# PEER feed-forward phase: PSUM pool for the norm transposes, layout of the gate evacuation, and two pacing constants

A Trainium2 kernel in Tile, reviewed for correctness before it was run.

## The reference

~~~python
import math
import jax, jax.numpy as jnp
from jax import lax
import numpy as np
D_MODEL = 1024
BATCH = 1
SEQ = 256
DEPTH = 2
GROUP_WIDTH = D_MODEL // 4
N_GROUPS = 5
MIX_WIDTH = N_GROUPS * GROUP_WIDTH
POOL_WINDOWS = (2, 4, 8, 16)
POOL_CH = GROUP_WIDTH // len(POOL_WINDOWS)
CONV_WIDTH = 31
SHORT_CONV_WIDTH = 3
DIFF_HEADS = 4
DIFF_HEAD_DIM = GROUP_WIDTH // (2 * DIFF_HEADS)
MEM_HEADS = 4
MEM_HEAD_DIM = GROUP_WIDTH // MEM_HEADS
N_MEM = 256
Q_BLOCK = 128
PEER_HEADS = 8
PEER_N_KEYS = 128
PEER_N_EXPERTS = PEER_N_KEYS * PEER_N_KEYS
PEER_TOPK = 16
PEER_QUERY_DIM = 256
PEER_HALF = PEER_QUERY_DIM // 2
PEER_CHUNK = 128
EPS = 1e-6
IN_COLS = 10 * GROUP_WIDTH
IN_SPLITS = (GROUP_WIDTH, 3 * GROUP_WIDTH, 6 * GROUP_WIDTH, 9 * GROUP_WIDTH)
kernel_name = 'hybrid_parallel_groups_peer_encoder'
def rmsnorm(x, g):
    xf = x.astype(jnp.float32)
    xf = xf * lax.rsqrt(jnp.mean(xf * xf, axis=-1, keepdims=True) + EPS)
    return xf.astype(x.dtype) * g
def layernorm(x, g, b):
    xf = x.astype(jnp.float32)
    mu = jnp.mean(xf, axis=-1, keepdims=True)
    var = jnp.mean(jnp.square(xf - mu), axis=-1, keepdims=True)
    return ((xf - mu) * lax.rsqrt(var + EPS)).astype(x.dtype) * g + b
def depthwise_conv(x, w):
    k = w.shape[0]
    pad = k // 2
    return lax.conv_general_dilated(x, w[:, None, :].astype(x.dtype), (1,), [(pad, pad)],
                                    dimension_numbers=('NWC', 'WIO', 'NWC'),
                                    feature_group_count=x.shape[-1])
def alibi_slopes(n):
    return 2.0 ** (-8.0 * jnp.arange(1, n + 1, dtype=jnp.float32) / n)
def pool_mixer(u, w, scale):
    b, s, _ = u.shape
    cs = jnp.concatenate([jnp.zeros((b, 1, GROUP_WIDTH), jnp.float32),
                          jnp.cumsum(u.astype(jnp.float32), axis=1)], axis=1)
    t = jnp.arange(s)
    outs = []
    for gi, win in enumerate(POOL_WINDOWS):
        lo = jnp.clip(t - win // 2, 0, s)
        hi = jnp.clip(t + win // 2, 0, s)
        csg = cs[:, :, gi * POOL_CH:(gi + 1) * POOL_CH]
        outs.append((csg[:, hi] - csg[:, lo]) / (hi - lo).astype(jnp.float32)[None, :, None])
    pooled = jnp.concatenate(outs, axis=-1).astype(u.dtype) - u
    y = jnp.einsum('bsgc,gcd->bsgd', pooled.reshape(b, s, len(POOL_WINDOWS), POOL_CH), w)
    return y.reshape(b, s, GROUP_WIDTH) * scale
def conformer_conv(u, dw, ln_g, ln_b, pw):
    a, gate = jnp.split(u, 2, axis=-1)
    h = a * jax.nn.sigmoid(gate)
    h = depthwise_conv(h, dw)
    h = jax.nn.silu(layernorm(h, ln_g, ln_b))
    return h @ pw
def diff_attention(u, qk_g, lam_p, subln_g, layer_idx):
    b, s, _ = u.shape
    q, k, v = jnp.split(u, 3, axis=-1)
    q = rmsnorm(q.reshape(b, s, 2, DIFF_HEADS, DIFF_HEAD_DIM), qk_g[0])
    k = rmsnorm(k.reshape(b, s, 2, DIFF_HEADS, DIFF_HEAD_DIM), qk_g[1])
    v = v.reshape(b, s, DIFF_HEADS, 2 * DIFF_HEAD_DIM)
    lam_init = 0.8 - 0.6 * math.exp(-0.3 * layer_idx)
    lp = lam_p.astype(jnp.float32)
    lam = jnp.exp(jnp.sum(lp[0] * lp[1])) - jnp.exp(jnp.sum(lp[2] * lp[3])) + lam_init
    slopes = alibi_slopes(DIFF_HEADS)
    scale = DIFF_HEAD_DIM ** -0.5
    nb = s // Q_BLOCK
    qb = q.reshape(b, nb, Q_BLOCK, 2, DIFF_HEADS, DIFF_HEAD_DIM).transpose(1, 0, 2, 3, 4, 5)
    starts = jnp.arange(nb, dtype=jnp.int32) * Q_BLOCK
    kpos = jnp.arange(s, dtype=jnp.int32)
    def block(args):
        qblk, start = args
        sc = jnp.einsum('bqjhd,bkjhd->bjhqk', qblk, k).astype(jnp.float32) * scale
        qpos = start + jnp.arange(Q_BLOCK, dtype=jnp.int32)
        dist = jnp.abs(qpos[:, None] - kpos[None, :]).astype(jnp.float32)
        sc = sc - slopes[:, None, None] * dist
        p = jax.nn.softmax(sc, axis=-1)
        a = p[:, 0] - lam * p[:, 1]
        return jnp.einsum('bhqk,bkhe->bqhe', a.astype(v.dtype), v)
    o = lax.map(block, (qb, starts))
    o = o.transpose(1, 0, 2, 3, 4).reshape(b, s, DIFF_HEADS, 2 * DIFF_HEAD_DIM)
    o = rmsnorm(o, subln_g) * (1.0 - lam_init)
    return o.reshape(b, s, GROUP_WIDTH)
def short_conv(u, w):
    h, bg, cg = jnp.split(u, 3, axis=-1)
    return bg * depthwise_conv(cg * h, w)
def memory_attention(u, mem, mem_g, w_kv, qk_g):
    b, s, _ = u.shape
    m = mem.shape[1]
    kv = rmsnorm(mem, mem_g) @ w_kv
    k, v = jnp.split(kv, 2, axis=-1)
    q = rmsnorm(u.reshape(b, s, MEM_HEADS, MEM_HEAD_DIM), qk_g[0])
    k = rmsnorm(k.reshape(b, m, MEM_HEADS, MEM_HEAD_DIM), qk_g[1])
    v = v.reshape(b, m, MEM_HEADS, MEM_HEAD_DIM)
    sc = jnp.einsum('bshd,bmhd->bhsm', q, k).astype(jnp.float32) * (MEM_HEAD_DIM ** -0.5)
    p = jax.nn.softmax(sc, axis=-1).astype(v.dtype)
    return jnp.einsum('bhsm,bmhe->bshe', p, v).reshape(b, s, GROUP_WIDTH)
def peer_ffn(xn, wq, subkeys, u_tab, v_tab):
    b, s, d = xn.shape
    q = (xn @ wq).reshape(b, s, PEER_HEADS, 2, PEER_HALF)
    sc = jnp.einsum('bshjc,hjkc->bshjk', q, subkeys).astype(jnp.float32)
    top_s, top_i = lax.top_k(sc, PEER_TOPK)
    cand = (top_s[..., 0, :, None] + top_s[..., 1, None, :]).reshape(b, s, PEER_HEADS, PEER_TOPK * PEER_TOPK)
    best, ci = lax.top_k(cand, PEER_TOPK)
    i1 = jnp.take_along_axis(top_i[..., 0, :], ci // PEER_TOPK, axis=-1)
    i2 = jnp.take_along_axis(top_i[..., 1, :], ci % PEER_TOPK, axis=-1)
    idx = i1 * PEER_N_KEYS + i2
    g = jax.nn.softmax(best, axis=-1)
    t = b * s
    nc = t // PEER_CHUNK
    idx_c = idx.reshape(nc, PEER_CHUNK, PEER_HEADS * PEER_TOPK)
    g_c = g.reshape(nc, PEER_CHUNK, PEER_HEADS * PEER_TOPK)
    x_c = xn.reshape(nc, PEER_CHUNK, d)
    def chunk(args):
        ic, gc, xc = args
        act = jax.nn.gelu(jnp.einsum('ckd,cd->ck', u_tab[ic], xc), approximate=False)
        return jnp.einsum('ck,ckd->cd', (gc * act).astype(v_tab.dtype), v_tab[ic])
    return lax.map(chunk, (idx_c, g_c, x_c)).reshape(b, s, d)
def setup_inputs(seed: int = 0) -> dict:
    key = jax.random.key(seed)
    ks = jax.random.split(key, 24)
    f32 = jnp.float32
    nrm = lambda k, shape, sc: jax.random.normal(k, shape, f32) * sc
    gain = lambda k, shape: 1.0 + 0.02 * jax.random.normal(k, shape, f32)
    L = DEPTH
    return {
        'x': nrm(ks[0], (BATCH, SEQ, D_MODEL), 1.0),
        'mem': nrm(ks[1], (BATCH, N_MEM, D_MODEL), 1.0),
        'norm_mix': gain(ks[2], (L, D_MODEL)),
        'w_in': nrm(ks[3], (L, D_MODEL, IN_COLS), D_MODEL ** -0.5),
        'pool_w': nrm(ks[4], (L, len(POOL_WINDOWS), POOL_CH, POOL_CH), POOL_CH ** -0.5),
        'pool_scale': 1.0 + 0.1 * jax.random.normal(ks[5], (L, GROUP_WIDTH), f32),
        'conv_dw': nrm(ks[6], (L, CONV_WIDTH, GROUP_WIDTH), CONV_WIDTH ** -0.5),
        'conv_ln_g': gain(ks[7], (L, GROUP_WIDTH)),
        'conv_ln_b': nrm(ks[8], (L, GROUP_WIDTH), 0.02),
        'conv_pw': nrm(ks[9], (L, GROUP_WIDTH, GROUP_WIDTH), GROUP_WIDTH ** -0.5),
        'diff_qk_norm': gain(ks[10], (L, 2, DIFF_HEAD_DIM)),
        'diff_lambda': nrm(ks[11], (L, 4, DIFF_HEAD_DIM), 0.1),
        'diff_subln': gain(ks[12], (L, 2 * DIFF_HEAD_DIM)),
        'sconv_w': nrm(ks[13], (L, SHORT_CONV_WIDTH, GROUP_WIDTH), SHORT_CONV_WIDTH ** -0.5),
        'mem_norm': gain(ks[14], (L, D_MODEL)),
        'w_mem_kv': nrm(ks[15], (L, D_MODEL, 2 * GROUP_WIDTH), D_MODEL ** -0.5),
        'mem_qk_norm': gain(ks[16], (L, 2, MEM_HEAD_DIM)),
        'group_norm': gain(ks[17], (L, MIX_WIDTH)),
        'w_out': nrm(ks[18], (L, MIX_WIDTH, D_MODEL), MIX_WIDTH ** -0.5),
        'norm_ffn': gain(ks[19], (L, D_MODEL)),
        'peer_wq': nrm(ks[20], (L, D_MODEL, PEER_HEADS * PEER_QUERY_DIM), D_MODEL ** -0.5),
        'peer_subkeys': nrm(ks[21], (L, PEER_HEADS, 2, PEER_N_KEYS, PEER_HALF), PEER_HALF ** -0.5),
        'peer_u': nrm(ks[22], (L, PEER_N_EXPERTS, D_MODEL), D_MODEL ** -0.5),
        'peer_v': nrm(ks[23], (L, PEER_N_EXPERTS, D_MODEL), 0.1),
    }
def reference(x, mem, norm_mix, w_in, pool_w, pool_scale, conv_dw, conv_ln_g, conv_ln_b, conv_pw,
              diff_qk_norm, diff_lambda, diff_subln, sconv_w, mem_norm, w_mem_kv, mem_qk_norm,
              group_norm, w_out, norm_ffn, peer_wq, peer_subkeys, peer_u, peer_v):
    b, s, _ = x.shape
    for l in range(DEPTH):
        xn = rmsnorm(x, norm_mix[l])
        proj = xn @ w_in[l]
        u_pool, u_conv, u_diff, u_sc, u_mem = jnp.split(proj, IN_SPLITS, axis=-1)
        y_pool = pool_mixer(u_pool, pool_w[l], pool_scale[l])
        y_conv = conformer_conv(u_conv, conv_dw[l], conv_ln_g[l], conv_ln_b[l], conv_pw[l])
        y_diff = diff_attention(u_diff, diff_qk_norm[l], diff_lambda[l], diff_subln[l], l)
        y_sc = short_conv(u_sc, sconv_w[l])
        y_mem = memory_attention(u_mem, mem, mem_norm[l], w_mem_kv[l], mem_qk_norm[l])
        cat = jnp.stack([y_pool, y_conv, y_diff, y_sc, y_mem], axis=2)
        cat = rmsnorm(cat, group_norm[l].reshape(N_GROUPS, GROUP_WIDTH)).reshape(b, s, MIX_WIDTH)
        x = x + cat @ w_out[l]
        x = x + peer_ffn(rmsnorm(x, norm_ffn[l]), peer_wq[l], peer_subkeys[l], peer_u[l], peer_v[l])
    return x
_drawn_inputs = setup_inputs
def setup_inputs(seed=0):
    import zlib
    import numpy as np
    out = dict(_drawn_inputs(seed))
    spreads = {}
    factors = {'conv_ln_g': 4.754,
     'conv_ln_b': 5.908,
     'diff_qk_norm': 3.719,
     'diff_subln': 6.019,
     'mem_norm': 4.048,
     'mem_qk_norm': 4.144,
     'group_norm': 2.714,
     'norm_ffn': 7.435}
    for name, (base, spread) in spreads.items():
        noise = np.random.default_rng([zlib.crc32(name.encode()), seed]).standard_normal(out[name].shape)
        drawn = base * np.exp(spread * noise) if base else spread * noise
        out[name] = __import__('jax').numpy.asarray(drawn.astype(out[name].dtype))
    for name, factor in factors.items():
        out[name] = (out[name] * factor).astype(out[name].dtype)
    return out
~~~

## The kernel before

This version passed the check below.

Parts that the change does not touch are left out, as marked.

~~~python
import math
from contextlib import ExitStack, nullcontext
import numpy as np
import concourse.bass as bass
import concourse.tile as tile
from concourse import mybir
from concourse.masks import make_identity
F32 = mybir.dt.float32
F32R = mybir.dt.float32r
BF16 = mybir.dt.bfloat16
I32 = mybir.dt.int32
U32 = mybir.dt.uint32
AF = mybir.ActivationFunctionType
ALU = mybir.AluOpType
AX = mybir.AxisListType
PSUM = bass.MemoryType.PSUM
P = 128
T = 256
D = 1024
NC = D // P
NK = 128
EPS = 1e-6
CONV_W = 31
V_LAST = 1
SPLIT_AHEAD = 300
LIMIT = 3
DMA_U = (0, 124)
CAST_AHEAD = 6
LOW_AHEAD = 5
AFTER = 3
MEM_CHUNK = 2
FIRST = {0: 1, 1: 2}
B_Q = 1.3
B_R = 1.7
B_G = 1.9
GATE_COST = 2.5
U_FREE = 64
W_IN_PAIRS = {"pool": 0, "conv_a": 2, "gate": 4, "diff_q": 6, "diff_k": 8, "diff_v": 10,
              "sc_h": 12, "sc_bg": 14, "sc_cg": 16, "mem_q": 18}
MIX = dict(pairs=["conv_a", "gate", "mem_q", "diff_q", "diff_k", "diff_v", "pool", "sc_h", "sc_bg", "sc_cg"],
           groups=[4, 3, 0, 1, 2], budget=2.2, conv_pool=0, conv=2, qk=0.5, diff=0.5, mem=1.4, pool=1, sc=1,
           out_after={4: ("rb", "diff"), 6: ("ms", 2), 7: ("rb", 2)})
PAIR_LEN = [16 // (a + 1) for a in range(16)]
PAIR_OFF = [sum(PAIR_LEN[:a]) for a in range(16)]
NPAIR = sum(PAIR_LEN)
VEC = {}
_n = 0
for _name, _w in (("norm_mix", 8), ("norm_ffn", 8), ("mem_norm", 8), ("conv_dw", 62), ("ln_g", 2), ("ln_b", 2),
                  ("pool_scale", 2), ("sconv_w", 6), ("group_norm", 10), ("dq", 1), ("dk", 1), ("subln", 1),
                  ("mq", 1), ("mk", 1), ("lam", 128)):
    VEC[_name] = (_n, _n + _w)
    _n += _w
NVEC = _n
class Stream:
    def __init__(self, tc, raw_pool, hl_pool, sources, ahead, split_ahead):
        self.tc, self.nc, self.raw_pool, self.hl_pool, self.sources = tc, tc.nc, raw_pool, hl_pool, sources
        self.ahead, self.split_ahead = ahead, split_ahead
        self.raw, self.parts = {}, {}
        self.n_raw = self.n_parts = self.n_cast = self.n_low = self.pos = 0
        self.last_slot = -1
        self.limit = len(sources)
        self.after = ()
    def slots(self, n):
        tag, self.last_slot = ("d", n) if n % 3 == 2 else ("", self.last_slot)
        return [self.hl_pool.tile([P, D], F32R, name=name, tag=name + tag) for name in ("w_hi", "w_lo")]
    def fill(self, upto=None):
        end = len(self.sources)
        while self.n_raw < min(end, self.pos + self.ahead, upto or end):
            src, how = self.sources[self.n_raw]
            if how != "dma":
                t = self.raw_pool.tile([P, D], F32, name="w_raw")
                self.last_load = self.nc.sync.dma_start(t, src)
                self.raw[self.n_raw] = t
            self.n_raw += 1
        while self.n_parts < min(self.n_raw, self.pos + self.split_ahead, self.limit):
            n = self.n_parts
            self.n_parts += 1
            if self.sources[n][1] == "dma":
                continue
            r = self.raw.pop(n)
            with ExitStack() as ctx:
                ctx.enter_context(self.tc.high_priority(SPLIT_AHEAD))
                for ins in self.after:
                    ctx.enter_context(self.tc.issue_after(ins.ins))
                self.after = ()
                hi, lo = self.slots(n)
                self.nc.scalar.copy(hi, r)
                self.nc.vector.tensor_sub(lo, r, hi.bitcast(F32))
            self.parts[n] = (hi, lo)
        while self.n_cast < min(end, self.pos + CAST_AHEAD):
# ... lines 91 to 97 left out
            self.n_cast += 1
        while self.n_low < min(self.n_cast, self.pos + LOW_AHEAD):
            src, how = self.sources[self.n_low]
            if how == "dma":
# ... lines 102 to 114 left out
class Background:
# ... lines 116 to 120 left out
    def step(self):
        g = min(self.gens, key=lambda e: e[0])
        try:
            cost = next(g[2])
# ... lines 125 to 142 left out
def build(tc, x, mem, w_in, w_kv, w_out, wq, u_t, v_t, subk, pool_w, conv_pw, vec, dist, inv_count, ind, out, depth=2,
          dbg=None):
    nc = tc.nc
    V, A, G = nc.vector, nc.scalar, nc.gpsimd
# ... lines 147 to 149 left out
    for l in range(depth):
# ... lines 151 to 153 left out
        queue([wq[l, b] for b in range(16)])
        for i in range(NK):
            sources.append((u_t[l, i], "dma" if len(sources) % 3 == 2 and DMA_U[0] <= i < DMA_U[1] else ""))
        queue([v_t[l, i] for i in range(NK)])
    with (
        tc.tile_pool(name="const", bufs=1) as cp,
        tc.tile_pool(name="raw", bufs=3) as raw_pool,
        tc.tile_pool(name="hl", bufs=2) as hl_pool,
        tc.tile_pool(name="xn", bufs=1) as xp,
        tc.tile_pool(name="mm", bufs=2, space=PSUM) as mm,
        tc.tile_pool(name="acc", bufs=2, space=PSUM) as accp,
    ):
        xt = cp.tile([P, 2, D], F32, name="xt")
        mem_r = cp.tile([P, T], F32, name="mem_r")
        stream = Stream(tc, raw_pool, hl_pool, sources, 4, 3)
        ident = cp.tile([P, P], F32, name="ident")
        make_identity(nc, ident)
        def load_vecs(l):
            t = cp.tile([P, NVEC], F32, name="vecs", bufs=2)
            nc.sync.dma_start(t, vec[l])
            return t
        iota_f = cp.tile([P, NK], BF16, name="iota_f")
        G.iota(iota_f, pattern=[[1, NK]], base=0, channel_multiplier=0, allow_small_or_imprecise_dtypes=True)
        mhalf = cp.tile([P, 1], F32, name="mhalf")
        V.memset(mhalf, -0.5)
        warm = cp.tile([P, 1], F32, name="warm")
        A.activation(warm, mhalf, AF.Exp)
        def vv(name, src=None):
            a, b = VEC[name]
            return (vecs if src is None else src)[:, a:b]
# ... lines 184 to 189 left out
        def rms_transposed(pool, psum, src, xs, gain, hi, lo, in_hi=False):
            with tc.high_priority():
                for tt in range(2):
                    s = xs[:, tt, :]
                    ss = xp.tile([P, 2], F32, name="rn_ss", bufs=2)
                    for hf in range(2):
# ... lines 196 to 201 left out
                    ms = xp.tile([P, 1], F32, name="rn_ms", bufs=2)
                    V.tensor_scalar(ms, ss[:, 0:1], ss[:, 1:2], EPS, op0=ALU.add, op1=ALU.add)
                    rs = xp.tile([P, 1], F32, name="rn_rs", bufs=2)
# ... lines 205 to 207 left out
                for c in range(NC):
                    if c % 2 == 0:
                        ps = psum([P, 2, T], "ps_t")
                        for k in range(2):
                            for tt in range(2):
                                nc.tensor.transpose(ps[:, k, tt * P:(tt + 1) * P], xs[:, tt, (c + k) * P:(c + k + 1) * P],
                                                    ident)
                    pf = ps[:, c % 2, :]
# ... lines 216 to 218 left out
                    if c == AFTER:
                        stream.release((a_ins, v_ins))
        def out_t_job(ps, hi, lo, xh, xl):
            for c in range(NC):
                wh, wl = hi[:, c * P:(c + 1) * P], lo[:, c * P:(c + 1) * P]
                nc.tensor.matmul(ps, wh, xh[:, c, :], start=(c == 0), stop=False)
                nc.tensor.matmul(ps, wh, xl[:, c, :], start=False, stop=False)
                nc.tensor.matmul(ps, wl, xh[:, c, :], start=False, stop=(c == NC - 1))
        def add_to_x(tt, hf, acc, store=False):
            k = slice(hf * 512, (hf + 1) * 512)
            with tc.high_priority():
                V.tensor_add(xt[:, tt, k], acc, xt[:, tt, k])
                if store:
                    nc.sync.dma_start(out[tt * P:(tt + 1) * P, k], xt[:, tt, k])
        def last_out_jobs(accs, jobs, store=False):
            for tt in range(2):
# ... lines 235 to 254 left out
        def pair_job(xh, xl, consume, budget):
            ps = mm.tile([P, 2, T], F32, name="ps_mm", tag="mm")
            for j in range(2):
                hi, lo = stream.next()
                out_t_job(ps[:, j, :], hi, lo, xh, xl)
                if j == 0:
                    bg.advance(budget)
# ... lines 262 to 265 left out
        def mem_load(mem_t, gains, weights=()):
            mh = xp.tile([P, NC, T], F32R, name="mh", tag="xh")
            ml = xp.tile([P, NC, T], F32R, name="ml", tag="xl")
            gain = vv("mem_norm", gains)
            with tc.high_priority() if not weights else nullcontext():
                for c in range(NC):
# ... lines 272 to 279 left out
        def mixer_phase(l, mp, pa):
            tags = {"ps_t": "at", "ps_v": "at", "ps_at": "at", "ps_ms": "o", "ps_rb": "st", }
            bufs = {"at": 2, "st": 1, "o": 1}
            def psum(shape, name):
                tag = tags.get(name, "o")
                return pa.tile(shape, F32, name=name, tag=tag, bufs=bufs[tag])
            lam_init = 0.8 - 0.6 * math.exp(-0.3 * l)
            def mt(shape, name, bufs=1, dt=F32, tag=None):
                return mp.tile(shape, dt, name=name, tag=tag or name, bufs=bufs)
# ... lines 289 to 295 left out
            if not l:
                nc.sync.dma_start(xt, x.rearrange("(a p) d -> p a d", p=P))
            mh, ml = mem_parts
            dqg = mt([P, 1], "dqg")
            V.tensor_scalar(dqg, vv("dq"), 32 ** -0.5, None, op0=ALU.mult)
            slg = mt([P, 1], "slg")
            V.tensor_scalar(slg, vv("subln"), 1.0 - lam_init, None, op0=ALU.mult)
            dkg, mqg, mkg, gng, lng = vv("dk"), vv("mq"), vv("mk"), vv("group_norm"), vv("ln_g")
            lp = vv("lam").rearrange("p (a d) -> p a d", a=4)
            lpr = mt([P, 2, 32], "lpr")
            V.tensor_mul(lpr, lp[:, 0::2, :], lp[:, 1::2, :])
# ... lines 307 to 313 left out
            def rstd_of(sq, indm, nh, which=None, factor=1.0):
                nc2 = 2 if nh else 1
                n = max(nh, 1)
                chunks = sq.shape[1]
                pn = psum([P, 2, nc2, 8], "ps_ms")
                for tt in range(2):
                    for c in range(chunks):
# ... lines 321 to 328 left out
                ex = mt([P, 2, nc2, n, P // n], f"rs_e{nc2}", bufs=2)
                A.copy(ex, ms[:, :, :, :, None].to_broadcast([P, 2, nc2, n, P // n]))
                pb = psum([P, nc2, 2, P], "ps_rb")
                for tt in range(2):
                    for c in range(nc2):
                        marks["rb", which] = nc.tensor.transpose(pb[:, c, tt, :], ex[:, tt, c].rearrange("p n k -> p (n k)"), ident)
                return pb.rearrange("p c a t -> p c (a t)")
            cat = {}
            marks.clear()
            if not l:
                A.activation(mem_t, mem_t, AF.Square)
                for n in (4, 2, 1):
                    V.tensor_add(mem_t[:, 0:n, :], mem_t[:, 0:n, :], mem_t[:, n:2 * n, :])
                A.copy(mem_r, rstd_of(mem_t[:, 0:1, :], ones_m, 0, "mem", 0.25)[:, 0, :])
            def spread_r():
                return mem_r[:, None, :].to_broadcast([P, 2, T])
            def group_norm_steps(g, y):
# ... lines 346 to 353 left out
                ch = mt([P, 2, T], "cat_h", bufs=5, dt=F32R)
                A.copy(ch, y)
                cl = mt([P, 2, T], "cat_l", bufs=5, dt=F32R)
                V.tensor_sub(cl, y, ch.bitcast(F32))
                cat[g] = (ch, cl)
                yield 1.3
            def evac(ps, name, bufs=1, tag=None):
                t = mt([P, 2, T], name, bufs=bufs, tag=tag)
                A.copy(t, ps)
                return t
            def head_norm_steps(ps, indm, gain, name, res, tag=None, scale=None):
# ... lines 365 to 378 left out
            def conv_steps(a_sb, sg):
# ... lines 380 to 383 left out
                ac = mt([P, 2, T], "cv_ac")
                dw = vv("conv_dw")
                for k in range(CONV_W):
                    w0, w1 = dw[:, k:k + 1], dw[:, CONV_W + k:CONV_W + k + 1]
# ... lines 388 to 399 left out
                    yield 0.4
                pm = psum([P, T], "ps_mu")
                for c in range(2):
                    nc.tensor.matmul(pm, ones_m, ac[:, c, :], start=(c == 0), stop=(c == 1))
# ... lines 404 to 412 left out
                sl = mt([P, 2, T], "cv_sl", tag="cv_sg")
                lnb = vv("ln_b")
                for c in range(2):
                    A.activation(sl[:, c, :], cen[:, c, :], AF.Silu, scale=lng[:, c:c + 1], bias=lnb[:, c:c + 1])
                py = psum([P, 2, T], "ps_pw")
                for m in range(2):
                    for c in range(2):
# ... lines 420 to 424 left out
            def transpose_v(vT, name, res):
                vz = mt([P, 2, 2, 2, P], name)
                zero(vz)
                ps = psum([P, 2, 2, P], "ps_v")
                for tt in range(2):
                    for c in range(2):
                        nc.tensor.transpose(ps[:, tt, c, :], vT[:, c, tt * P:(tt + 1) * P], ident)
                for hh in range(2):
                    s = slice(64 * hh, 64 * hh + 64)
                    A.copy(vz[:, :, :, hh, s], ps[:, :, :, s])
                res[name] = vz
            def transpose_a(a_qt):
                ps = psum([P, 2, 2, P], "ps_at")
                for kc in range(2):
                    for qt in range(2):
                        nc.tensor.transpose(ps[:, kc, qt, :], a_qt[qt][:, kc * P:(kc + 1) * P], ident)
                aT = mt([P, 2, T], "aT", bufs=4)
                A.copy(aT, ps.rearrange("p k q t -> p k (q t)"))
                return aT
            def attend(dst, aT, vz, c):
                po = psum([P, T], "ps_o")
                for hh in range(2):
                    for kc in range(2):
                        nc.tensor.matmul(po, vz[:, kc, c, hh, :], aT[hh][:, kc, :],
                                         start=(hh == 0 and kc == 0), stop=(hh == 1 and kc == 1))
                A.copy(dst, po)
            def diff_steps(q, kz, vz):
                osb = mt([P, 2, T], "df_o")
                for c in range(2):
                    aT = []
                    for hh in range(2):
                        h = 2 * c + hh
                        a_qt = []
                        for qt in range(2):
                            ps = accp.tile([P, 2, T], F32, name="ps_s", tag="acc")
                            for j in range(2):
                                nc.tensor.matmul(ps[:, j, :], q[:, j, qt * P:(qt + 1) * P], kz[:, h, j, :],
                                                 start=True, stop=True)
                            sc = mt([P, 2, T], "df_sc", bufs=3)
                            V.scalar_tensor_tensor(sc, dist_t[:, qt, None, :].to_broadcast([P, 2, T]),
                                                   -(2.0 ** (-2 * (h + 1))), ps, op0=ALU.mult, op1=ALU.add)
                            nm = mt([P, 2], "df_nm", bufs=3)
                            V.tensor_reduce(nm, sc, axis=AX.X, op=ALU.max, negate=True)
                            yield 1.2
                            s = mt([P, 2], "df_s", bufs=3)
# ... lines 470 to 491 left out
            def mem_steps(q, kz, vz):
                y = mt([P, 2, T], "y_mem", bufs=4, tag="y")
                for c in range(2):
                    a_tiles = [[None, None], [None, None]]
                    for qt in range(2):
                        ps = accp.tile([P, 2, T], F32, name="ps_s", tag="acc")
                        for hh in range(2):
                            nc.tensor.matmul(ps[:, hh, :], q[:, c, qt * P:(qt + 1) * P], kz[:, c, hh, :],
                                             start=True, stop=True)
                        nm = mt([P, 2], "mm_nm", bufs=3)
                        V.tensor_reduce(nm, ps, axis=AX.X, op=ALU.max, negate=True)
                        V.tensor_scalar(nm, nm, 0.125, None, op0=ALU.mult)
                        yield 0.7
# ... lines 505 to 519 left out
            def sconv_steps(h_sb, bg_sb, cg_sb):
# ... lines 521 to 524 left out
                y = mt([P, 2, T], "y_sc", tag="sc_h")
                sw = vv("sconv_w")
                for k in range(3):
                    for c in range(2):
# ... lines 529 to 538 left out
            def pool_steps(up):
# ... lines 540 to 559 left out
                yield 0.0
                ps = psum([P, 2, T], "ps_pl")
                for c in range(2):
                    nc.tensor.matmul(ps[:, c, :], pw[:, c, :], pooled[:, c, :], start=True, stop=True)
                y = mt([P, 2, T], "y_pool", bufs=4, tag="y")
                psc = vv("pool_scale")
                for c in range(2):
                    A.activation(y[:, c, :], ps[:, c, :], AF.Identity, scale=psc[:, c:c + 1])
# ... lines 568 to 579 left out
            def diff_k(ps):
                def steps():
# ... lines 582 to 584 left out
                    for h in range(4):
                        r = slice(32 * h, 32 * h + 32)
                        A.copy(kz[r, h, :, :], res["df_k"][r])
                    res["df_kz"] = kz
                    yield 0.0
# ... lines 590 to 599 left out
            def pool_in(ps):
                up = mt([P, 2, 288], "pl_u")
                zero(up)
                A.copy(up[:, :, 16:16 + T], ps)
                bg.add(pool_steps(up), MIX["pool"])
            def mem_k(ps):
                def steps():
# ... lines 607 to 609 left out
                    for hh in range(2):
                        r = slice(64 * hh, 64 * hh + 64)
                        A.copy(kz[r, :, hh, :], res["mm_k"][r])
                    res["mm_kz"] = kz
                    yield 0.0
# ... lines 615 to 627 left out
            B = MIX["budget"]
# ... lines 629 to 632 left out
            with tc.issue_after(stream.last_load.ins):
# ... lines 634 to 639 left out
                for g in range(4):
                    r = slice(64 * (g % 2), 64 * (g % 2) + 64)
                    nc.sync.dma_start(pw[r, g // 2, r], pool_w[l, g])
            xs = mt([P, 2, D], "xs")
            xh = xp.tile([P, NC, T], F32R, name="xh", tag="xh")
            xl = xp.tile([P, NC, T], F32R, name="xl", tag="xl")
            rms_transposed(mp, psum, xt, xs, vv("norm_mix"), xh, xl)
            handlers = {
                "conv_a": keep("conv_a"), "gate": gate, "diff_k": diff_k, "diff_v": diff_v, "mem_q": mem_q, "pool": pool_in,
                "diff_q": lambda ps: bg.add(head_norm_steps(ps, ind32, dqg, "df_q", res), MIX["qk"]),
                "sc_h": keep("sc_h"), "sc_bg": keep("sc_bg"),
                "sc_cg": lambda ps: bg.add(sconv_steps(hold["sc_h"], hold["sc_bg"], ps), MIX["sc"]),
            }
            for name in MIX["pairs"]:
                pair_job(xh, xl, handlers[name], B)
            bg.drain()
            return cat
        def out_projection(cat):
            accs = [[p.tile([P, 512], F32, name="acc_o", tag=t) for _ in range(2)] for p, t in ((mm, "mm"), (accp, "acc"))]
            for n, g in enumerate(MIX["groups"]):
                ch, cl = cat[g]
                last = n == len(MIX["groups"]) - 1
                if last:
                    stream.limit = stream.pos + LIMIT
                w = []
                for c in range(2):
                    w.append(stream.next())
                    if not last:
                        with ExitStack() as ctx:
                            if 2 * n + c in MIX["out_after"]:
                                ctx.enter_context(tc.issue_after(marks[MIX["out_after"][2 * n + c]].ins))
                            out_job(accs, ch[:, c, :], cl[:, c, :], *w[c], n == 0 and c == 0)
            last_out_jobs(accs, [(ch[:, c, :], cl[:, c, :], *w[c]) for c in range(2)])
        def peer_phase(l, pp, pb):
            nonlocal vecs
            def psum(shape, name):
                return accp.tile(shape, F32, name=name, tag="acc")
            def pt(shape, name, bufs=1, dt=F32, tag=None):
                return pp.tile(shape, dt, name=name, bufs=bufs, tag=tag or name)
            xh = xp.tile([P, NC, T], F32R, name="xh", tag="xh")
            xl = xp.tile([P, NC, T], F32R, name="xl", tag="xl")
            hf = pt([P, NK * T], "H")
            H = hf.rearrange("p (i t) -> p i t", t=T)
            o = U_FREE * T
            def carve(n, dt=F32):
                nonlocal o
                s = hf[:, o:o + n]
                o += n
                assert o <= NK * T
                return s if dt is F32 else s.bitcast(dt)
            q_flat = carve(4096)
            xs = q_flat[:, 0:2 * D].rearrange("p (a d) -> p a d", a=2)
            qT = q_flat.rearrange("p (h j t) -> p h j t", h=8, j=2)
            rms_transposed(pp, psum, xt, xs, vv("norm_ffn"), xh, xl, True)
            sk = carve(2048).rearrange("p (a k) -> p a k", a=16)
            nc.sync.dma_start(sk, subk[l])
            i1T = pt([P, T], "i1T", dt=BF16)
            i2T = pt([P, T], "i2T", dt=BF16)
            gT = pt([P, T], "gT")
            rest = pt([P, T], "rest")
            iota_b, offs, steps = [carve(128, BF16).rearrange("p (a k) -> p a k", k=16) for _ in range(3)]
            G.iota(iota_b, pattern=[[1, 16], [0, 16]], base=0, channel_multiplier=0, allow_small_or_imprecise_dtypes=True)
            for a in range(16):
                G.memset(offs[:, a, :], float(PAIR_OFF[a]))
                G.memset(steps[:, a, :], float(PAIR_LEN[a - 1] if a else 0))
            work = [carve(128) for _ in range(2)]
            qb = q_flat.bitcast(BF16).rearrange("p (n a k) -> p n a k", n=32, a=16)
            ge, dx, prod = qb[:, 0:8], (qb[:, 8:16], qb[:, 16:24]), qb[:, 24:32]
            tree = [carve(n, BF16).rearrange("p (m k) -> p m k", k=16) for n in (512, 256, 128)]
            tabs = []
            for tt in range(2):
                tabs.append(dict(
                    top_s=carve(256).rearrange("p (h j k) -> p h j k", h=8, j=2),
                    top_i=carve(256, U32).rearrange("p (h j k) -> p h j k", h=8, j=2),
                    top_f=carve(256).rearrange("p (h j k) -> p h j k", h=8, j=2),
                    cand=carve(8 * NPAIR).rearrange("p (h n) -> p h n", h=8),
                    diff=carve(P, BF16).rearrange("p (j h k) -> p j h k", j=2, h=8),
                    best=carve(P).rearrange("p (h k) -> p h k", h=8),
                    bi=carve(P, U32).rearrange("p (h k) -> p h k", h=8),
                    bib=carve(P // 2, BF16).rearrange("p (h k) -> p h k", h=8),
                    bb=carve(P // 2, BF16).rearrange("p (h k) -> p h k", h=8),
                    fin=carve(3 * P).rearrange("p (a k) -> p a k", a=3),
                    gs=carve(8)))
            high = pt([P, P], "high", dt=F32R, tag="a1", bufs=2)
            done = {"q": 0, "routing": False, "u": 0, "g": 0}
            def score_steps(tt):
                tb = tabs[tt]
                for hq in range(4):
                    while done["q"] < 2 * hq + 2:
                        yield None
                    ps = psum([P, 4, NK], "ps_sc")
                    for r in range(4):
                        hj = 4 * hq + r
                        nc.tensor.matmul(ps[:, r, :], qT[:, hj // 2, hj % 2, tt * P:(tt + 1) * P], sk[:, hj, :],
                                         start=True, stop=True)
                    for r in range(4):
                        hj = 4 * hq + r
                        h, j = hj // 2, hj % 2
                        m0, m1 = tb["top_s"][:, h, j, 0:8], tb["top_s"][:, h, j, 8:16]
                        V.max(m0, ps[:, r, :])
                        V.max_index(tb["top_i"][:, h, j, 0:8], m0, ps[:, r, :])
                        V.match_replace(work[tt], m0, ps[:, r, :], -3e38)
                        V.max(m1, work[tt])
                        V.max_index(tb["top_i"][:, h, j, 8:16], m1, work[tt])
                        yield 1.2
                top_s, top_f, cand, diff = tb["top_s"], tb["top_f"], tb["cand"], tb["diff"]
                V.tensor_copy(top_f, tb["top_i"])
                tf = top_f.rearrange("p h j k -> p j h k")
                V.tensor_copy(diff[:, :, :, 0:1], tf[:, :, :, 0:1])
# ... lines 749 to 772 left out
            def best_steps(tt):
                tb = tabs[tt]
                best, bi, cand = tb["best"], tb["bi"], tb["cand"]
                wk = work[tt][:, :NPAIR]
                for j in range(2):
                    A.copy(dx[j], tb["diff"][:, j, :, :, None].to_broadcast([P, 8, 16, 16]))
                for h in range(8):
                    m0, m1 = best[:, h, 0:8], best[:, h, 8:16]
# ... lines 781 to 785 left out
                    yield 0.8
                fin, gs, bib, bb = tb["fin"], tb["gs"], tb["bib"], tb["bb"]
                gx = fin[:, 2, :].rearrange("p (h k) -> p h k", h=8)
                V.tensor_sub(gx, best, best[:, :, 0:1].to_broadcast([P, 8, 16]))
# ... lines 790 to 793 left out
                yield from pick(k1, bib, offs, dx[0])
                yield from pick(bb, None, None, steps[:, None, :, :].to_broadcast([P, 8, 16, 16]))
                V.tensor_sub(bb, bib, bb)
                yield from pick(k2, bb, iota_b, dx[1])
                V.tensor_reduce(gs, gx, axis=AX.X, op=ALU.add)
                V.reciprocal(gs, gs)
                V.tensor_mul(gx, gx, gs[:, :, None].to_broadcast([P, 8, 16]))
                yield 0.8
                ps = psum([P, 3, P], "ps_rt")
                for i in range(3):
                    nc.tensor.transpose(ps[:, i, :], fin[:, i, :], ident)
                s = slice(tt * P, (tt + 1) * P)
                A.copy(i1T[:, s], ps[:, 0, :])
                A.copy(i2T[:, s], ps[:, 1, :])
                A.copy(gT[:, s], ps[:, 2, :])
                A.copy(high, gT[:, s])
                V.tensor_sub(rest[:, s], gT[:, s], high.bitcast(F32))
                yield 0.4
            def routing_steps():
                yield from score_steps(0)
                yield from score_steps(1)
                yield from best_steps(0)
                yield from best_steps(1)
                done["routing"] = True
                yield None
                while done["g"] < T:
                    gate_step()
                    yield GATE_COST
            GT = 4
            one_hots = {}
            def gate_one_hots(g):
                s = slice(GT * g, GT * g + GT)
                a2, a1 = [pt([P, GT, NK], n, bufs=2, dt=dt) for n, dt in (("a2", F32R), ("a1", BF16))]
                for a, key in ((a1, i1T), (a2, i2T)):
                    V.tensor_tensor(out=a, in0=iota_f[:, None, :].to_broadcast([P, GT, NK]),
                                    in1=key[:, s, None].to_broadcast([P, GT, NK]), op=ALU.is_equal)
                ag = pt([P, GT, 2, NK], "ag", bufs=2, dt=F32R)
                for t in range(GT):
                    k = GT * g + t
                    A.activation(ag[:, t, 0, :], a1[:, t, :], AF.Identity, scale=gT[:, k:k + 1])
                V.tensor_mul(ag[:, :, 1, :], a1, rest[:, s, None].to_broadcast([P, GT, NK]))
                one_hots[g] = (a2, ag)
            def gate_group(g):
                a2, ag = one_hots.pop(g)
                u = done["u"]
                ps = pb.tile([P, GT, 2, NK], F32, name="ps_g", tag="acc")
                for t in range(GT):
                    nc.tensor.matmul(ps[:, t].rearrange("p a i -> p (a i)"), a2[:, t, :],
                                     ag[:, t].rearrange("p a i -> p (a i)"), start=True, stop=True)
                tb = slice(GT * g, GT * g + GT)
                low = pt([P, GT, NK], "low", tag="tmp", bufs=2)
                A.copy(low, ps[:, :, 1, :])
                if u < NK:
                    V.tensor_add(H[:, u:, tb].rearrange("p i t -> p t i"), ps[:, :, 0, u:], low[:, :, u:])
                V.tensor_add(low[:, :, :u], ps[:, :, 0, :u], low[:, :, :u])
                V.tensor_mul(H[:, :u, tb].rearrange("p i t -> p t i"), low[:, :, :u],
                             H[:, :u, tb].rearrange("p i t -> p t i"))
                done["g"] = GT * (g + 1)
            def gate_step():
                g = done["g"] // GT
                if g not in one_hots:
                    gate_one_hots(g)
                if g + 1 < T // GT:
                    gate_one_hots(g + 1)
                gate_group(g)
            def u_pair(i, budget):
                def put(ps):
                    g = done["g"]
                    sl = H[:, i:i + 2, :]
                    if g:
                        tmp = pt([P, 2, T], "tmp", bufs=2)
                        A.activation(tmp[:, :, :g], ps[:, :, :g], AF.Gelu)
                        V.tensor_mul(sl[:, :, :g], tmp[:, :, :g], sl[:, :, :g])
                    if g < T:
                        A.activation(sl[:, :, g:], ps[:, :, g:], AF.Gelu)
                    done["u"] = i + 2
                pair_job(xh, xl, put, budget)
            parts = {}
            def split_a(i):
                if i >= NK or i in parts:
                    return
                src = H[:, i:i + 2, :]
                ah = pt([P, 2, T], "a_hi", bufs=2, dt=F32R, tag="a2")
                A.copy(ah, src)
                al = pt([P, 2, T], "a_lo", bufs=2, dt=F32R, tag="ag")
                V.tensor_sub(al, src, ah.bitcast(F32))
                parts[i] = (ah, al)
            accs, ending = [], []
            def v_units(lo_i, hi_i, budget):
                if not accs:
                    for _ in range(2):
                        acc = pb.tile([P, 2, 512], F32, name="acc_v", tag="acc")
                        accs.append([acc[:, 0, :], acc[:, 1, :]])
                split_a(lo_i)
                for i in range(lo_i, hi_i):
                    hi, lo = stream.next()
                    ah, al = parts[i & ~1]
                    job = (ah[:, i & 1, :], al[:, i & 1, :], hi, lo)
                    if i < NK - V_LAST:
                        out_job(accs, *job, i == 0)
                    else:
                        ending.append(job)
                    if not i & 1 and i + 2 < hi_i:
                        split_a(i + 2)
                    bg.advance(budget)
            bg.add(routing_steps())
            for h in range(8):
                def put(ps, h=h):
                    A.copy(qT[:, h], ps)
                    done["q"] = h + 1
                pair_job(xh, xl, put, B_Q)
            for i in range(0, NK, 2):
                u_pair(i, B_G if done["routing"] else B_R)
                while i + 2 >= U_FREE and not done["routing"]:
                    bg.step()
# ... lines 909 to 916 left out
        for l in range(depth):
            with tc.tile_pool(name=f"mix{l}", bufs=1) as mp:
                with tc.tile_pool(name=f"pa{l}", bufs=1, space=PSUM) as pa:
                    cat = mixer_phase(l, mp, pa)
                out_projection(cat)
            with (
                tc.tile_pool(name=f"pb{l}", bufs=2, space=PSUM) as pb,
                tc.tile_pool(name=f"peer{l}", bufs=1) as pp,
            ):
                peer_phase(l, pp, pb)
def layout(i):
    f = np.float32
    L = i["w_in"].shape[0]
    def blocks(w):
        n = w.shape[2] // P
        return np.ascontiguousarray(w.reshape(L, NC, P, n, P).transpose(0, 3, 2, 1, 4).reshape(L, n, P, D))
    vec = np.zeros((L, P, NVEC), f)
# ... lines 934 to 938 left out
    put("norm_mix", cols(i["norm_mix"]))
    put("norm_ffn", cols(i["norm_ffn"]))
    put("mem_norm", cols(i["mem_norm"]))
    put("conv_dw", i["conv_dw"].reshape(L, CONV_W, 2, P).transpose(0, 3, 2, 1).reshape(L, P, 62))
# ... lines 943 to 947 left out
    put("dq", np.tile(i["diff_qk_norm"][:, 0], (1, 4))[:, :, None])
    put("dk", np.tile(i["diff_qk_norm"][:, 1], (1, 4))[:, :, None])
    put("subln", np.tile(i["diff_subln"], (1, 2))[:, :, None])
    put("mq", np.tile(i["mem_qk_norm"][:, 0], (1, 2))[:, :, None])
    put("mk", np.tile(i["mem_qk_norm"][:, 1], (1, 2))[:, :, None])
# ... lines 953 to 964 left out
    return {
# ... lines 966 to 970 left out
        "wq": blocks(i["peer_wq"]),
        "u_t": np.ascontiguousarray(i["peer_u"].reshape(L, NK, P, NC, P).transpose(0, 1, 4, 3, 2)).reshape(L, NK, P, D),
        "v_t": i["peer_v"].reshape(L, NK, P, D),
        "subk": np.ascontiguousarray(i["peer_subkeys"].reshape(L, 16, NK, P).transpose(0, 3, 1, 2)),
        "pool_w": i["pool_w"],
        "conv_pw": i["conv_pw"],
# ... lines 977 to 981 left out
def kernel(**inputs):
# ... lines 983 to 986 left out
    aps = {k: nc.dram_tensor(k, a.shape, mybir.dt.from_np(a.dtype), kind="ExternalInput").ap() for k, a in arrays.items()}
    out = nc.dram_tensor("out", (T, D), F32, kind="ExternalOutput").ap()
    with tile.TileContext(nc, schedule_with_timeline_sim=True) as tc:
        build(tc, **aps, out=out, depth=inputs["w_in"].shape[0])
    r = run_bass_kernel_spmd(nc, [arrays], core_ids=[0])
    return r.results[0]["out"].reshape(1, T, D)
~~~

## The change

The change shortens the hand-over into the PEER phase and makes gate evacuation cheaper. The transposes of the feed-forward norm take their PSUM from `pb`, which is idle at that point, so they need not wait for the out-projection accumulators in `accp`. The gate product is evacuated expert-major, token-minor, so that `low` and the slices of `H` run in the same order with tokens innermost. `LOW_AHEAD` and `B_G` are retuned to the new pace of the DMA-split weights and the gate work.

~~~diff
--- before.py
+++ after.py
@@ -25,15 +25,15 @@
 SPLIT_AHEAD = 300
 LIMIT = 3
 DMA_U = (0, 124)
 CAST_AHEAD = 6
-LOW_AHEAD = 5
+LOW_AHEAD = 4
 AFTER = 3
 MEM_CHUNK = 2
 FIRST = {0: 1, 1: 2}
 B_Q = 1.3
 B_R = 1.7
-B_G = 1.9
+B_G = 1.75
 GATE_COST = 2.5
 U_FREE = 64
 W_IN_PAIRS = {"pool": 0, "conv_a": 2, "gate": 4, "diff_q": 6, "diff_k": 8, "diff_v": 10,
               "sc_h": 12, "sc_bg": 14, "sc_cg": 16, "mem_q": 18}
@@ -689,9 +689,9 @@
                 return s if dt is F32 else s.bitcast(dt)
             q_flat = carve(4096)
             xs = q_flat[:, 0:2 * D].rearrange("p (a d) -> p a d", a=2)
             qT = q_flat.rearrange("p (h j t) -> p h j t", h=8, j=2)
-            rms_transposed(pp, psum, xt, xs, vv("norm_ffn"), xh, xl, True)
+            rms_transposed(pp, lambda shape, name: pb.tile(shape, F32, name=name, tag="acc"), xt, xs, vv("norm_ffn"), xh, xl, True)
             sk = carve(2048).rearrange("p (a k) -> p a k", a=16)
             nc.sync.dma_start(sk, subk[l])
             i1T = pt([P, T], "i1T", dt=BF16)
             i2T = pt([P, T], "i2T", dt=BF16)
@@ -840,15 +840,15 @@
                 for t in range(GT):
                     nc.tensor.matmul(ps[:, t].rearrange("p a i -> p (a i)"), a2[:, t, :],
                                      ag[:, t].rearrange("p a i -> p (a i)"), start=True, stop=True)
                 tb = slice(GT * g, GT * g + GT)
-                low = pt([P, GT, NK], "low", tag="tmp", bufs=2)
-                A.copy(low, ps[:, :, 1, :])
+                low = pt([P, NK, GT], "low", tag="tmp", bufs=2)
+                pv = ps.rearrange("p t a i -> p a i t")
+                A.copy(low, pv[:, 1])
+                V.tensor_add(low[:, :u], pv[:, 0, :u], low[:, :u])
+                V.tensor_mul(H[:, :u, tb], low[:, :u], H[:, :u, tb])
                 if u < NK:
-                    V.tensor_add(H[:, u:, tb].rearrange("p i t -> p t i"), ps[:, :, 0, u:], low[:, :, u:])
-                V.tensor_add(low[:, :, :u], ps[:, :, 0, :u], low[:, :, :u])
-                V.tensor_mul(H[:, :u, tb].rearrange("p i t -> p t i"), low[:, :, :u],
-                             H[:, :u, tb].rearrange("p i t -> p t i"))
+                    V.tensor_add(H[:, u:, tb], pv[:, 0, u:], low[:, u:])
                 done["g"] = GT * (g + 1)
             def gate_step():
                 g = done["g"] // GT
                 if g not in one_hots:
~~~

## The check

The check is the build for the chip, then a run in the instruction-level simulator with its race detector on. The run must end, and the outputs must be finite and agree with the reference within bounds. The ways it can end:

A. it passes
B. a data race: two accesses to the same memory (SBUF, PSUM or DRAM) that nothing orders, a PSUM bank conflict among them
C. a semaphore race: a wait that different increments can meet, or an increment or clear that is not ordered with a wait and can change what the wait sees
D. deadlock or hang: instructions wait on each other for ever, whether the build finds the cycle, the simulator stops, or the run times out
E. NaN or inf turns up in an output or on the way
F. wrong values: finite, but they differ from the reference by more than the check allows
G. a read of memory that was never written or still holds another tile's data, or an access out of bounds
H. the build refuses the kernel: no space, an operand or instruction that the hardware rules do not allow, or a check of the builder such as low-precision accumulation
I. the chip stops the program with an error

## The review, before the run

**PSUM space.** `mm` and `accp` hold two banks each. Pool `pb` has one tag, "acc", with two slots. Its largest tiles, `ps_g` [P, 4, 2, 128] and `acc_v` [P, 2, 512], are 4096 bytes, or two banks. That gives 2 + 2 + 4 = 8 banks, exactly all of PSUM. The new `ps_t` [P, 2, 256] is 2048 bytes and fits in a two-bank slot, so nothing grows. Small-then-large tiles on one tag already occur: `high` (512 bytes) precedes `a1` (1024 bytes) on tag "a1".

**Order in `pb`.** `rms_transposed` makes four `ps_t` tiles over the two slots. Each is read by the hi/lo writes of its two chunks and then freed. The first `ps_g` follows in code order, and `acc_v` comes after the gates. The banks come from `pa{l}`, which closes before `out_projection(cat)`. The transposes read `xs`, which depends on the finished `xt`, so no transpose waits on a tile that waits on it. `stream.release((a_ins, v_ins))` still names instructions whose inputs do not depend on the released splits. No cycle is visible.

**Call signature.** The lambda takes `(shape, name)`, and `rms_transposed` calls `psum([P, 2, T], "ps_t")`. `ps_sc` and `ps_rt` keep the old `accp` helper.

**Gate layout.** `pv = ps.rearrange("p t a i -> p a i t")` has element steps a:128, i:1, t:256. `pv[:, 1]` is [P, 128, 4], matching `low` [P, NK, GT], and `low[p, i, t]` receives `ps[p, t, 1, i]`. `pv[:, 0, :u]`, `low[:, :u]` and `H[:, :u, tb]` are all [P, u, 4] in (i, t) order. The upper part is [P, 128-u, 4] on all three operands. The largest PSUM offset is 896 + 127 = 1023 with a = 1, inside the 1024-element tile. Two free dimensions per operand are well within an engine pattern. Each Vector instruction has only one PSUM operand.

**Moved add.** The `H[:, u:, tb]` add now comes last. The add into `low[:, :u]` and the product touch only i < u, so `low[:, u:]` still holds the low half when it is read. For u = 128 the `if u < NK` guard skips the empty slice. An empty `:u` slice at u = 0 would be the same exposure as before. The score steps alone cost 2 × 16 × 1.2 = 38.4, so routing is unlikely to end before the first U pair.

**Shared tag "tmp".** `low` is still 512 fp32 elements with two slots, the same size as `tmp`. The order of allocations within a gate step is unchanged.

**`H` overlap with the carved scratch.** Gates run only after `done["routing"] = True`, and the loop forces routing before U reaches `U_FREE`. The set of `H` bytes written per gate is unchanged. Only the iteration order differs.

**`B_G` 1.75.** There are 64 groups at 2.5, or 160 units, so a smaller budget can leave more groups after the last U pair. `put` reads `done["g"]` when it is traced, so any U/gate interleaving gives the same product. The `u < NK` guard shows that groups traced after all of U are expected. The drain before `v_units` is in the omitted lines. It matters because `acc_v` takes both `pb` slots and V needs every token gated.

**`LOW_AHEAD` 4.** At position q, splits reach q+2, casts q+5 and lows q+3. A DMA-split low part is therefore still handled three positions before its use and after its cast. For the "d" slots (n % 3 == 2), the low write of n comes at position n-3 and the next non-DMA split n+3 at n+1. First-write order on `w_lod` is preserved.

**Numerics.** The same additions and multiplications run on the same operands. Each matmul in `ps_g` has `start=True, stop=True` and nothing accumulates across them, so the transposes' leftover written-bits do not matter.

**Least trust:** the `ps_t` tiles on the `pb` tag, for mixed slot size and early reuse of `pa` banks, together with the unseen drain behind the smaller `B_G`.

Chances: A 93%, B 1%, C 0.5%, D 2%, E 0.5%, F 1%, G 1%, H 1%, I 0%.

Forecast: A

## The result

The version passed the check. It also gave the right result on a Trainium2 chip.

## Which parts matter

Each of these was run through the same check:

- the change without its part at lines 29 to 29 (from `LOW_AHEAD = 5`) of the kernel before: passed the check
- the change without its part at lines 693 to 693 (from `rms_transposed(pp, psum, xt, xs, vv("norm_ffn"), xh, xl, True)`) of the kernel before: passed the check
- the change without its part at lines 844 to 850 (from `low = pt([P, GT, NK], "low", tag="tmp", bufs=2)`) of the kernel before: passed the check

## Why

**Room in PSUM.** The PSUM pools open in the PEER phase are `mm`, `accp` and `pb`. The first two hold two one-bank slots each. The largest tiles on `pb`'s tag "acc", `ps_g` and `acc_v`, are 4096 bytes, so its two slots take four banks. That is eight of eight before and after the change, because `ps_t` at 2048 bytes goes into a slot that already existed. A separate tag for `ps_t` would have asked for at least one more bank, and the build would have had none to give (not run).

**Order on the "acc" tag of `pb`.** In code order the four `ps_t` tiles come first, then the `ps_g` tiles, then `acc_v`. Each `ps_t` is filled by transposes and read for two chunks, after which its slot can go on. The transposes need `xs`, which comes from `xt`, which the out-projection finishes earlier in the code. No holder of a slot waits for something that needs that slot. The lambda `lambda shape, name: pb.tile(shape, F32, name=name, tag="acc")` takes the arguments that `psum([P, 2, T], "ps_t")` passes. The banks of `pa` can be reused because its block closes before `pb` opens. The run without this part also passed, so both homes for the transposes work.

**The gate layout.** `pv = ps.rearrange("p t a i -> p a i t")` only reorders steps: a by 128, i by 1, t by 256. The largest offset, 3·256 + 128 + 127 = 1023, is the tile's last element. `pv[:, 0, :u]`, `low[:, :u]` and `H[:, :u, tb]` are all [P, u, 4]; the upper part is [P, 128-u, 4] on every side. The matmuls still write `ps[:, t]` in the old order, so the writers are untouched. Had one old slice `low[:, :, :u]` stayed behind, it would have applied `u` to the four-long token dimension (not run). The run with the old layout restored also passed.

**The moved add.** `V.tensor_add(low[:, :u], pv[:, 0, :u], low[:, :u])` changes `low` in place, and the add into `H[:, u:, tb]` now follows it. The two cover disjoint experts, so `low[:, u:]` still holds the copied low half. An in-place add over the whole of `low`, with the later add unchanged, would have counted the high half twice for i ≥ u (not run).

**Pacing.** `put` reads `done["g"]` and `gate_group` reads `done["u"]` when each is traced. Each (expert, token) cell is written by the earlier of the two and multiplied by the later, wherever the budget places them. In the lines shown, a smaller `B_G` moves the meeting point and leaves that product the same. `LOW_AHEAD = 4` keeps the low half behind the cast and three positions before its use; with the old value 5 the version also passed.

**What stays open.** `B_G` has no run of its own; 1.75 stands in every run shown of the changed version. The drain before the V part lies in omitted lines and is vouched for by the passing result alone. No run shows timings.

## On a chip

The PSUM page of the Trainium skill says that two engines in the same bank and quadrant at once raise an error and spoil data on the chip. The check's race detector counts a PSUM bank conflict among the data races, and the run ended without one. The result also reports the right output on a Trainium2 chip, which agrees with that for the run made. Whether the PSUM reads with tokens innermost (a step of 1024 bytes) are quicker or slower is not shown.

## The review in hindsight

The forecast was right. The deciding steps were the bank count, "2 + 2 + 4 = 8 banks", the allocation order on the "acc" tag, and the check that "`low[:, u:]` still holds the low half when it is read".

One step was left half done: "The score steps alone cost 2 × 16 × 1.2 = 38.4, so routing is unlikely to end before the first U pair." The other side of the comparison was missing. With the one `bg.advance(budget)` printed in `pair_job`, eight query pairs at `B_Q` give 10.4, and the first U pair adds 1.7 before its `put`, so about 12.1 units are spent against 38.4. A second call per pair in the omitted lines of `pair_job` would at most double that, to 24.2, still below 38.4. If `advance`, which is omitted, charges the yielded costs, this closes the empty-slice worry rather than calling it unlikely.

The review also did not discuss PSUM accesses by two engines on one bank. The tile dependencies on `ps` cover this, and the new view leaves them in place. Placing least trust in `pb` and the unseen drain was reasonable given the omitted lines.

## What to carry to other kernels

When a tile moves to another PSUM pool, add up the banks with the largest tile of each tag times its slots. Then list the first writes on that tag in code order and check that no holder of a slot waits for something that needs that slot. When an evacuation changes axis order, write out shape and steps for every operand, and check any in-place update against reads that now come after it. For pacing constants, look for state read at trace time and check that every interleaving gives the same product.
